# A change to a kernel

A Trainium2 kernel in raw Bass. Each change is traced through the code before it is run; then its result is given, and at the end why.

## The inputs

From the reference program:

~~~python
D_MODEL = 2048
BATCH = 1
SEQ = 256
DEPTH = 1
DEC_BATCH = 8
DEC_SEQ = 1
PAST_LEN = 2048
PAGE_SIZE = 128
HEAD_DIM = 64
N_HEADS_A = 16
N_KV_A = 2
G_A = N_HEADS_A // N_KV_A
N_HEADS_B = 16
D_A = N_HEADS_A * HEAD_DIM
D_B = N_HEADS_B * HEAD_DIM
D_MIX = D_A + D_B
D_IN = D_A + 2 * N_KV_A * HEAD_DIM + 3 * D_B
WINDOW_A = 128
DILATIONS = ((128, 1), (512, 4), (2048, 16))
WINDOW_B_MAX = 2048
ROT_DIM = HEAD_DIM // 4
ROPE_THETA = 500000.0
D_FF = 5632
CONV_W = 3
BLOCK = 128
EPS = 1e-6
NEG = -1e30
kernel_name = 'hymba_swa_sink_dilated_convffn_step'
_drawn_inputs = setup_inputs
def setup_inputs(seed: int = 0) -> dict:
    key = jax.random.key(seed)
    ks = jax.random.split(key, 24)
    def nrm(k, shape, scale):
        return jax.random.normal(k, shape, jnp.float32) * scale
    na = min(WINDOW_A, PAST_LEN)
    nbf = min(WINDOW_B_MAX, PAST_LEN)
    return {
        'x_prompt': nrm(ks[0], (BATCH, SEQ, D_MODEL), 1.0),
        'x_sample': nrm(ks[1], (DEC_BATCH, DEC_SEQ, D_MODEL), 1.0),
        'cache_a_k': nrm(ks[2], (DEPTH, DEC_BATCH, na, N_KV_A, HEAD_DIM), 1.0),
        'cache_a_v': nrm(ks[3], (DEPTH, DEC_BATCH, na, N_KV_A, HEAD_DIM), 1.0),
        'cache_b_k': nrm(ks[4], (DEPTH, DEC_BATCH, nbf, N_HEADS_B, HEAD_DIM), 1.0),
        'cache_b_v': nrm(ks[5], (DEPTH, DEC_BATCH, nbf, N_HEADS_B, HEAD_DIM), 1.0),
        'state_conv': nrm(ks[6], (DEPTH, DEC_BATCH, CONV_W - 1, D_FF), 1.0),
        'w_in': nrm(ks[7], (DEPTH, D_MODEL, D_IN), D_MODEL ** -0.5),
        'w_out': nrm(ks[8], (DEPTH, D_MIX, D_MODEL), D_MIX ** -0.5),
        'attn_sinks': nrm(ks[9], (DEPTH, N_KV_A, G_A), 0.5),
        'g_out_a': 1.0 + nrm(ks[10], (DEPTH, D_A), 0.05),
        'g_out_b': 1.0 + nrm(ks[11], (DEPTH, D_B), 0.05),
        'g_pre_mix': 1.0 + nrm(ks[12], (DEPTH, D_MODEL), 0.05),
        'g_post_mix': 1.0 + nrm(ks[13], (DEPTH, D_MODEL), 0.05),
        'g_pre_ffn': 1.0 + nrm(ks[14], (DEPTH, D_MODEL), 0.05),
        'g_post_ffn': 1.0 + nrm(ks[15], (DEPTH, D_MODEL), 0.05),
        'w_gate': nrm(ks[16], (DEPTH, D_MODEL, D_FF), D_MODEL ** -0.5),
        'w_up': nrm(ks[17], (DEPTH, D_MODEL, D_FF), D_MODEL ** -0.5),
        'conv_w': nrm(ks[18], (DEPTH, CONV_W, D_FF), CONV_W ** -0.5),
        'conv_b': nrm(ks[19], (DEPTH, D_FF), 0.02),
        'w_down': nrm(ks[20], (DEPTH, D_FF, D_MODEL), D_FF ** -0.5),
    }
def setup_inputs(seed=0):
    import zlib
    import numpy as np
    out = dict(_drawn_inputs(seed))
    spreads = {}
    factors = {'attn_sinks': 4.401, 'conv_b': 4.979}
    for name, (base, spread) in spreads.items():
        noise = np.random.default_rng([zlib.crc32(name.encode()), seed]).standard_normal(out[name].shape)
        drawn = base * np.exp(spread * noise) if base else spread * noise
        out[name] = __import__('jax').numpy.asarray(drawn.astype(out[name].dtype))
    for name, factor in factors.items():
        out[name] = (out[name] * factor).astype(out[name].dtype)
    return out
~~~

## The kernel

This version passes the check below. Parts that the changes do not touch are left out, as marked.

~~~python
from contextlib import ExitStack
import numpy as np
import concourse.bass as bass
from concourse import mybir
F32 = mybir.dt.float32
F32R = mybir.dt.float32r
ALU = mybir.AluOpType
ACT = mybir.ActivationFunctionType
AX = mybir.AxisListType
P = 128
D_MODEL, D_FF = 2048, 5632
HD, H_A, KV_A, H_B = 64, 16, 2, 16
SEQ, NDEC, PAST = 256, 8, 2048
TOK = SEQ + NDEC
# ... lines 15 to 18 left out
NEG = 1e30
MT = D_MODEL // P
OT = 8
FT = D_FF // P
CH = 1024
RING = 4
G_IN = 17
G_OUT = D_MODEL // 256
G_FF = D_FF // 256
N_IN, N_OUTA, N_OUTB, N_GU, N_DOWN = G_IN * 4, G_OUT * 2, G_OUT * 2, G_FF * 8, 2 * FT
# ... lines 29 to 35 stand in the diff
B_OUTB = STEPS
B_GU = B_OUTB + N_OUTB
B_DOWN = B_GU + N_GU
KEYS_B = 320
KB = KEYS_B + 1
KA = WINDOW_A + 1
KSPLIT_B = ((0, 128), (128, 256), (256, KB))
KSPLIT_A = ((0, 65), (65, KA))
C_GPM, C_GQM, C_GPF, C_GQF = 0, 16, 32, 48
C_GOUT = 64
C_CW = 80
# ... lines 47 to 51 left out
T_MA, T_MB, T_COS, T_SIN, T_MD = 0, 384, 768, 768 + TOK, 768 + 2 * TOK
N_TAB = T_MD + KB
# ... lines 54 to 59 left out
GROUPS = groups_in()
GI = {(kind, t): gi for gi, (kind, t, _) in enumerate(GROUPS)}
def q_group(T):
    return GI[("qB", T)] if T < 4 else GI[("qA", T - 4)]
def group_end(gi):
    return 4 * (gi + 1) if gi < G_IN else N_IN + 2 * (gi - G_IN + 1)
# ... lines 66 to 82 stand in the diff
    "aload": [63],
    "A": [57, 58, 59, 60, 61, 62, 63, 64, 65, 66, 67, 68, 69, 70, 71, 72],
    "aS": [70],
    "aT": [71],
    "aR": [74],
# ... lines 88 to 92 left out
def make_plan():
    plan = {n: [] for n in range(-1, N_ATT + 1)}
    add = lambda n, *s: plan[n].append(s)
    for gi in range(G_IN):
        add(4 * gi + 4, "evac", gi)
    for g in range(G_OUT):
        add(N_IN + 2 * g + 2, "evac", G_IN + g)
    add(2, "ss")
# ... lines 101 to 108 stand in the diff
            add(s0 + STEP["T"][t], "T", t, a)
# ... lines 110 to 122 stand in the diff
        add(STEP["W0"][j], "W", 0, j)
    add(STEP["ND0"][0], "ND", 0)
    add(53, "vtr", 4)
    add(54, "vdec")
# ... lines 127 to 142 left out
    return plan
PLAN = make_plan()
ORDER = {}
for _n in sorted(PLAN):
# ... lines 147 to 153 stand in the diff
    return MISC.index((kind,) + args)
class Line:
    def __init__(self, eng, sem):
        self.eng, self.sem, self.n, self.at = eng, sem, 0, 0
    def do(self, ins):
        ins.then_inc(self.sem, 1)
        self.n += 1
        return self.n
    def need(self, n):
        self.eng.wait_ge(self.sem, self.at + n)
    def step(self, ins):
        self.need(self.do(ins))
    def loop(self, i, per):
        self.at, self.start, self.per = i * per, self.n, per
    def end(self, trips):
        assert self.n - self.start == self.per
        self.at = 0
# ... lines 171 to 177 stand in the diff
            return ctx.enter_context(nc.semaphore(name))
        def sb(name, shape, dt=F32, into=ctx):
            return into.enter_context(nc.sbuf_tensor(name, shape, dt))
        xT = sb("xT", [P, MT, TOK])
# ... lines 182 to 185 left out
        ident = sb("ident", [P, P])
        ones = sb("ones", [P, P])
        eps = sb("eps", [P, 1])
        rB = sb("rB", [P, TOK])
# ... lines 190 to 196 left out
        with ExitStack() as att:
            def sa(name, shape, dt=F32):
                return sb(name, shape, dt, att)
            tab = sa("tab", [P, N_TAB])
            oBh = sa("oBh", [P, OT, TOK], F32R)
            oBl = sa("oBl", [P, OT, TOK], F32R)
            qs = sa("qs", [P, 2, 2, TOK])
            ks = sa("ks", [P, 2, 2, TOK])
# ... lines 205 to 212 stand in the diff
            vnA = sa("vnA", [P, 2, P])
            onat = sa("onat", [P, 2, OT * P])
            Sm = sa("Sm", [P, 2, 384])
            PT = sa("PT", [P, 2, 384])
            r1 = sa("r1", [P, 2, TOK])
            sh = sa("sh", [P, 2, TOK])
            junk = sh[:, :, 0:256]
# ... lines 220 to 228 stand in the diff
                KtA = sb("KtA", [P, NDEC, KA], F32, a2)
                VtA = sb("VtA", [65, 2, NDEC, P], F32, a2)
                aSc = sb("aSc", [65, 256], F32, a2)
# ... lines 232 to 241 stand in the diff
            gl = sb("gl", [P, FT, TOK], F32R, ffn)
            U = sb("U", [P, 2, NU], F32, ffn)
            cv = sb("cv", [P, 2, NU - 2], F32, ffn)
            ge = sb("ge", [P, 2, TOK], F32, ffn)
# ... lines 246 to 249 left out
        U_dec = U[:, :, SEQ + 2:NU].rearrange("p k (s c) -> p k s c", c=3)
        def per_head(c):
            return small[:, c:c + 16].rearrange("p (t b a) -> p t b a", t=2, b=2)
        mn, ll, es, rl = (per_head(c) for c in (0, 16, 32, 48))
# ... lines 254 to 260 stand in the diff
        x_landed = [sem(f"x_landed{c}") for c in range(4)]
        gains_landed, par_landed = sem("gains_landed"), sem("par_landed")
        tab_landed = sem("tab_landed")
# ... lines 264 to 271 left out
        evac_done = sem("evac_done")
        misc_ready = sem("misc_ready")
        misc_free = sem("misc_free")
# ... lines 275 to 280 left out
        o_taken = sem("o_taken")
        sinkarg_ready = sem("sinkarg_ready")
        sinkexp_ready = sem("sinkexp_ready")
# ... lines 284 to 294 stand in the diff
        od_sq = sem("od_sq")
# ... lines 296 to 302 stand in the diff
        x1_ready, h2h_ready, h2l_ready = sem("x1_ready"), sem("h2h_ready"), sem("h2l_ready")
        sum_ready = sem("sum_ready")
        rB_ready = sem("rB_ready")
# ... lines 306 to 322 left out
        def _(sp):
            def load(c, src):
                n, slot, _ = c
# ... lines 326 to 366 stand in the diff
            for c in range(1, 4):
                sp.dma_start(xT[:, 4 * c:4 * c + 4], d["x"][:, 4 * c:4 * c + 4]).then_inc(x_landed[c], 16)
                load(chunk(0, 0, 4, c), d["w_in"][GROUPS[0][2], c])
            sp.dma_start(par[:, C_CW:], d["par"][:, C_CW:]).then_inc(par_landed, 16)
            sp.dma_start(ident[:], d["ident"]).then_inc(tab_landed, 16)
# ... lines 372 to 379 stand in the diff
            with sp.Fori(0, G_FF) as i:
                for j in range(4):
                    load(chunk(B_GU, i, 8, j), d["w_gate"][i * 4 + j])
# ... lines 383 to 387 left out
            for jj in (0, 1, 5, 2, 3, 6, 4, 7):
                sp.wait_ge(out_ready[jj], 1)
                sp.dma_start(d["out_y"][:, 2 * jj:2 * jj + 2], yT[:, 2 * jj:2 * jj + 2]).then_inc(stored, 16)
            sp.wait_ge(stored, 16 * (MT // 2))
        @block.scalar
        def _(act):
            line = Line(act, act_line)
            def split(c):
# ... lines 396 to 399 left out
                nc.scalar.copy(wh[:, slot], raw[:, slot]).then_inc(hi_ready, 1)
            def free_misc(ins):
                ins.then_inc(misc_free, 1)
            def stage(kind, *a):
                if kind == "ss":
                    act.wait_ge(misc_ready, misc(kind, *a) + 1)
                    act.wait_ge(const_ready, 1)
                    free_misc(nc.scalar.activation(rms[:], ps[:, B_M, 0:TOK], ACT.Sqrt, bias=eps[:], scale=1.0 / D_MODEL))
                elif kind == "vtr":
                    T, = a
                    act.wait_ge(misc_ready, misc(kind, *a) + 1)
                    if 2 <= T < 4:
                        act.wait_ge(pv_ready, number("V", T - 2, 3))
                    if T == 4:
                        nc.scalar.copy(vnA[:], ps[:, B_M, 0:256].rearrange("p (b c) -> p b c", b=2)).then_inc(misc_free, 1)
                    else:
                        nc.scalar.copy(vn[:, T % 2], ps[:, B_M].rearrange("p (b c) -> p b c", b=2)).then_inc(misc_free, 1)
# ... lines 417 to 431 stand in the diff
                    p = n % 2
                    act.wait_ge(masked_ready, n)
                    line.do(nc.scalar.activation(Sm[:, p, 0:P], Sm[:, p, 0:P], ACT.Exp, scale=-1.0,
                                                 bias=mn[:, T % 2, 0, h:h + 1], accum_out=ll[:, T % 2, 0, h:h + 1]))
                    nc.scalar.activation(Sm[:, p, P:384], Sm[:, p, P:384], ACT.Exp, scale=-1.0,
                                         bias=mn[:, T % 2, 1, h:h + 1],
                                         accum_out=ll[:, T % 2, 1, h:h + 1]).then_inc(exp_ready, 1)
                elif kind == "T":
# ... lines 440 to 443 left out
                    nc.scalar.copy(PT[:, n % 2], ps[:, B_T, 0:384]).then_inc(pt_copied, 1)
# ... lines 445 to 448 left out
                elif kind == "aS":
                    act.wait_ge(misc_ready, misc(kind, *a) + 1)
                    line.do(nc.scalar.copy(aSc[0:65, 0:128], ps[0:65, B_M, 0:128]))
                    nc.scalar.copy(aSc[0:64, 128:256], ps[0:64, B_M, 128:256]).then_inc(misc_free, 1)
                elif kind == "aT":
                    act.wait_ge(a_min, 1)
                    nc.scalar.activation(aP[:], ps[:, B_M, 0:KA], ACT.Exp, scale=-1.0, bias=amn,
                                         accum_out=al).then_inc(misc_free, 1)
                    nc.scalar.activation(aes, aes, ACT.Exp).then_inc(a_exp, 1)
                elif kind == "aR":
# ... lines 459 to 480 stand in the diff
                    for b in range(2):
                        for c in range(2):
                            k = line.do(nc.scalar.activation(
# ... lines 484 to 489 left out
                    nc.scalar.activation(rm2, ss2, ACT.Sqrt, bias=eps[:], scale=1.0 / (OT * P)).then_inc(norm_a, 1)
                elif kind == "W":
                    X, j = a
                    act.wait_ge(misc_ready, misc(kind, *a) + 1)
                    dst = oBh[:, j, 0:SEQ] if X == 0 else hh[:, j, 0:SEQ]
                    nc.scalar.activation(dst, ps[:, B_M, 0:SEQ], ACT.Copy,
                                         scale=par[:, C_GOUT + 8 * X + j:C_GOUT + 8 * X + j + 1]).then_inc(oh_ready, 1)
                elif kind == "ND":
                    X, = a
                    act.wait_ge(od_sum, X + 1)
                    nc.scalar.activation(rd[:, 1], rd[:, 0], ACT.Sqrt, bias=eps[:], scale=1.0 / (OT * P)).then_inc(norm_a, 1)
                    act.wait_ge(od_gained, X + 1)
                    dst = oBh[:, :, SEQ:TOK] if X == 0 else hh[:, 0:OT, SEQ:TOK]
                    nc.scalar.copy(dst, od[:, 3]).then_inc(oh_ready, 1)
# ... lines 504 to 506 left out
            for j in range(MT):
                if j % 4 == 0:
                    act.wait_ge(x_landed[j // 4], 16)
                nc.scalar.activation(hh[:, j], xT[:, j], ACT.Copy,
                                     scale=par[:, C_GPM + j:C_GPM + j + 1]).then_inc(xh_ready, 1)
# ... lines 512 to 540 left out
            for jj in range(MT // 2):
                act.wait_ge(x1_ready, jj + 1)
                for j in (2 * jj, 2 * jj + 1):
                    nc.scalar.activation(hh[:, j], xT[:, j], ACT.Copy,
                                         scale=par[:, C_GPF + j:C_GPF + j + 1]).then_inc(h2h_ready, 1)
            def ffn_gate(i, first):
# ... lines 547 to 554 left out
                if first:
                    act.wait_ge(sum_ready, 2)
                    nc.scalar.activation(rms[:], ps[:, B_M, 0:TOK], ACT.Sqrt, bias=eps[:],
                                         scale=1.0 / D_MODEL).then_inc(norm_a, 1)
                act.wait_ge(u_ready, i + 1)
                for k in range(2):
                    nc.scalar.activation(cv[:, k], U[:, k, 0:NU - 2], ACT.Identity,
                                         scale=par[:, bass.ds(i * 2 + (C_CW + k), 1)],
# ... lines 563 to 592 left out
            nc.scalar.activation(rms[:], ps[:, 4, 0:TOK], ACT.Sqrt, bias=eps[:], scale=1.0 / D_MODEL).then_inc(norm_a, 1)
        @block.vector
        def _(dve):
# ... lines 596 to 601 left out
            def wide(x, n=2):
                return x.unsqueeze(1).to_broadcast([x.shape[0], n, x.shape[1]])
# ... lines 604 to 609 left out
            def evac(gi):
                dve.wait_ge(weights_used, group_end(gi))
                b = 2 * (gi % 2)
                src = ps[:, b:b + 2, 0:TOK]
                if gi >= G_IN:
                    g = gi - G_IN
                    V.tensor_copy(yT[:, 2 * g:2 * g + 2], src).then_inc(evac_done, 1)
                    return
                kind, t, _ = GROUPS[gi]
# ... lines 619 to 625 stand in the diff
                    line.do(V.tensor_copy(kdup[0:64, 1], kA[64:128]))
                    V.tensor_copy(kdup[64:128, 1], kA[64:128]).then_inc(evac_done, 1)
# ... lines 628 to 634 stand in the diff
                    line.step(rotate(qs[:, t % 2], src, 2, -SCALE))
                    kv = t // 2
                    for half in range(2):
# ... lines 638 to 641 left out
                        if half == 0:
                            line.do(ins)
                        else:
                            ins.then_inc(evac_done, 1)
# ... lines 646 to 660 stand in the diff
                elif kind == "ss":
                    dve.wait_ge(misc_free, misc(kind, *a) + 1)
                    dve.wait_ge(misc_ready, misc(kind, *a) + 1)
                    dve.wait_ge(tab_landed, 32)
                    dve.wait_ge(par_landed, 16)
                    line.do(V.tensor_scalar(sinkn, par[:, C_SINK:C_SINK + H_A + 1], -1.0, None, ALU.mult))
                    line.step(V.reciprocal(rB[:], rms[:]))
# ... lines 668 to 674 stand in the diff
                    p = n % 2
                    dve.wait_ge(scores_ready, n)
                    if n > 2:
# ... lines 678 to 685 left out
                    V.tensor_tensor_reduce(
                        out=Sm[:, p, P:384], in0=ps[:, B_S, P:384], in1=tab[:, m + P:m + 384], scale=1.0, scalar=init,
                        op0=ALU.add, op1=ALU.min, accum_out=mn[:, T % 2, 1, h:h + 1]).then_inc(masked_ready, 1)
                elif kind == "L":
# ... lines 690 to 692 left out
                    V.tensor_tensor(es[:, T % 2], mn[:, T % 2], wide(sk), ALU.add).then_inc(sinkarg_ready, 1)
                elif kind == "O":
# ... lines 695 to 697 left out
                    if T >= 4:
                        dve.wait_ge(misc_ready, misc("W", 0, 2 * (T - 4) + 1) + 1)
# ... lines 700 to 704 left out
                    for b in range(2):
                        ins = V.tensor_tensor(
# ... lines 707 to 713 left out
                elif kind == "aT":
                    dve.wait_ge(misc_ready, misc(kind, *a) + 1)
# ... lines 716 to 721 left out
                    V.tensor_scalar(aP[:], aP[:], ari, None, ALU.mult).then_inc(a_p, 1)
                elif kind == "aV":
                    dve.wait_ge(misc_ready, misc(kind, *a) + 1)
                    o = ps[:, B_M, 0:P].rearrange("p (s h) -> p s h", h=H_A)
                    for kv in range(2):
                        for half in range(2):
# ... lines 728 to 730 left out
                            if (kv, half) == (1, 1):
                                ins.then_inc(misc_free, 1)
                            else:
# ... lines 734 to 751 stand in the diff
                    V.tensor_scalar(bP[:], bP[:], bri, None, ALU.mult).then_inc(b_p, 1)
                elif kind == "N":
                    X, = a
                    dve.wait_ge(norm_a, 2 * X + 1)
# ... lines 756 to 762 left out
                elif kind == "W":
                    X, j = a
                    dve.wait_ge(oh_ready, number_oh(kind, *a))
                    hi = oBh[:, j, 0:SEQ] if X == 0 else hh[:, j, 0:SEQ]
                    lo = oBl[:, j, 0:SEQ] if X == 0 else hh[:, OT + j, 0:SEQ]
                    V.scalar_tensor_tensor(lo, ps[:, B_M, 0:SEQ], par[:, C_GOUT + 8 * X + j:C_GOUT + 8 * X + j + 1],
                                           hi.bitcast(F32), ALU.mult, ALU.subtract).then_inc(misc_free, 1)
# ... lines 770 to 776 stand in the diff
                    dve.wait_ge(misc_ready, misc(kind, *a) + 1)
                    V.tensor_reduce(rd[:, 0], ps[:, B_M, 0:OT * NDEC].rearrange("p (j s) -> p s j", s=NDEC),
                                    AX.X, ALU.add).then_inc(od_sum, 1)
                    dve.wait_ge(norm_a, 2 * X + 2)
# ... lines 781 to 783 left out
                    V.tensor_tensor(od[:, 3], od[:, 2], g, ALU.mult).then_inc(od_gained, 1)
                    dve.wait_ge(oh_ready, number_oh(kind, *a))
                    dve.wait_ge(od_gained, X + 1)
                    hi = oBh[:, :, SEQ:TOK] if X == 0 else hh[:, 0:OT, SEQ:TOK]
                    lo = oBl[:, :, SEQ:TOK] if X == 0 else hh[:, OT:2 * OT, SEQ:TOK]
                    V.tensor_tensor(lo, od[:, 3], hi.bitcast(F32), ALU.subtract).then_inc(misc_free, 1)
# ... lines 790 to 792 left out
            for j in range(MT):
                dve.wait_ge(xh_ready, j + 1)
                V.scalar_tensor_tensor(hl[:, j], xT[:, j], par[:, C_GPM + j:C_GPM + j + 1],
                                       hh[:, j].bitcast(F32), ALU.mult, ALU.subtract).then_inc(xl_ready, 1)
# ... lines 797 to 831 left out
            def ffn(i, first):
# ... lines 833 to 846 left out
                for tap in (1, 2):
                    for k in range(2):
                        ins = V.scalar_tensor_tensor(
# ... lines 850 to 873 left out
            for half in range(2):
# ... lines 875 to 880 left out
                for m in range(8):
                    dve.wait_ge(ysq2_ready, 8 * half + m + 1)
                    j = 8 * half + m
                    V.tensor_scalar(yT[:, j], ps[:, (m + 4) % 8, 0:TOK], par[:, C_GQF + j:C_GQF + j + 1], None,
                                    ALU.mult).then_inc(down_v, 1)
            dve.wait_ge(norm_a, 7)
            V.reciprocal(rB[:], rms[:]).then_inc(rB_ready, 1)
# ... lines 888 to 894 left out
        def _(pool):
            line = Line(pool, pool_line)
            G = nc.gpsimd
            def stage(kind, *a):
                if kind == "evac":
                    gi, = a
                    if gi >= G_IN:
                        return
                    what, t, _ = GROUPS[gi]
                    if what == "kvA":
                        pool.wait_ge(evac_done, gi + 1)
                        G.dma_start(d["out_ka"], kA[:]).then_inc(other_stored, 16)
                        G.dma_start(d["out_va"], vT[:, 0]).then_inc(v_stored, 16)
                    elif what == "kB":
                        pool.wait_ge(evac_done, gi + 1)
                        G.dma_start(d["out_kb"][t], ks[:, t % 2]).then_inc(kv_stored[t % 2], 16)
# ... lines 911 to 932 stand in the diff
                    G.tensor_copy(KtA[:, :, 64], kA[:, SEQ:TOK]).then_inc(aq_ready, 1)
# ... lines 934 to 939 stand in the diff
                                ALU.mult).then_inc(xsq_ready, 1)
            for n in range(N_ATT + 1):
                for s in PLAN[n]:
                    stage(*s)
            def clear_squares():
                G.memset(sqa[:], 0.0).then_inc(ysq_used, 1)
            def add_squares(c, k):
                pool.wait_ge(ysq_ready, k + (8 * c + 1))
                pool.wait_ge(ysq_used, k + (SUMS * c + 1))
                src = sq2 if c == 1 and k % 2 else sq[:]
                G.tensor_tensor(sqa[:], sqa[:], src, ALU.add).then_inc(ysq_used, 1)
            pool.wait_ge(misc_free, len(MISC))
# ... lines 952 to 958 left out
            for jj in range(OWN, MT // 2):
                y2 = yT[:, 2 * jj:2 * jj + 2]
                G.tensor_tensor(y2, y2, rB[:].unsqueeze(1).to_broadcast([P, 2, TOK]), ALU.mult).then_inc(yr_ready, 1)
# ... lines 962 to 1000 left out
        def _(pe):
# ... lines 1002 to 1018 left out
            def take_misc(kind, *a):
                n = misc(kind, *a)
                if n:
                    pe.wait_ge(misc_free, n)
            def stage(kind, *a):
                if kind == "ss":
                    pe.wait_ge(const_ready, 2)
                    for j in range(MT):
                        if j % 4 == 0:
# ... lines 1028 to 1042 stand in the diff
                    pe.wait_ge(evac_done, GI[("vB", T) if T < 4 else ("kvA", 0)] + 1)
                    take_misc(kind, *a)
                    w = 2 if T < 4 else 1
                    for b in range(2):
# ... lines 1047 to 1049 left out
                    ins.then_inc(misc_ready, 1)
                elif kind == "vdec":
                    take_misc(kind, *a)
                    nc.tensor.transpose(ps[0:NDEC, B_M, 0:P], vT[:, 0, SEQ:TOK], ident[:]).then_inc(misc_ready, 1)
                elif kind == "S":
                    T, h = a
                    n = number(kind, *a)
                    pe.wait_ge(evac_done, (GI[("kB", T)] if T < 4 else q_group(T)) + 1)
# ... lines 1058 to 1091 left out
                elif kind == "aS":
# ... lines 1093 to 1099 left out
                    ins.then_inc(misc_ready, 1)
                elif kind == "aT":
# ... lines 1102 to 1105 left out
                    ins.then_inc(misc_ready, 1)
                elif kind == "aR":
# ... lines 1108 to 1111 left out
                    ins.then_inc(misc_ready, 1)
                elif kind == "aV":
                    pe.wait_ge(VtA_full, 16)
                    take_misc(kind, *a)
                    for s in range(NDEC):
                        for c, (k0, k1) in enumerate(KSPLIT_A):
                            ins = nc.tensor.matmul(ps[:, B_M, H_A * s:H_A * s + H_A], VtA[0:k1 - k0, c, s],
# ... lines 1119 to 1130 stand in the diff
                    pe.wait_ge(onat_scaled, X + 1)
                    take_misc(kind, *a)
                    for b in range(2):
                        ins = nc.tensor.transpose(ps[:, B_M, P * b:P * b + P], onat[:, b, P * j:P * j + P], ident[:])
                    ins.then_inc(misc_ready, 1)
                elif kind == "ND":
                    X, = a
                    pe.wait_ge(od_sq, X + 1)
                    take_misc(kind, *a)
                    nc.tensor.matmul(ps[:, B_M, 0:OT * NDEC], ones[:], od[:, 1].rearrange("p j s -> p (j s)"),
                                     start=True, stop=True).then_inc(misc_ready, 1)
# ... lines 1142 to 1149 left out
            for n in range(N_ATT):
                if n < N_IN:
                    gi, c = n // 4, n % 4
                    if c == 0 and gi >= 2:
                        pe.wait_ge(evac_done, gi - 1)
# ... lines 1155 to 1227 left out
def shape_tables():
    tab = np.zeros((P, N_TAB), np.float32)
# ... lines 1230 to 1254 left out
    return np.array(sorted(dist, reverse=True))
def kernel(**inputs):
# ... lines 1257 to 1259 left out
    asc = np.ascontiguousarray
# ... lines 1261 to 1263 left out
    arrays = {
# ... lines 1265 to 1270 left out
    arrays["par"] = asc(np.concatenate([
# ... lines 1272 to 1274 left out
        st.reshape(P, FT * 2 * NDEC), np.broadcast_to(sinks, (P, H_A)), np.tile(sinks, NDEC)[:, None],
    ], axis=1))
# ... lines 1277 to 1280 left out
    for n in ("w_gate", "w_up"):
        w = v[n][0].reshape(4, 4, P, G_FF, 256)
        arrays[n] = asc(w.transpose(3, 0, 2, 1, 4)).reshape(4 * G_FF, P, CH)
    w = v["w_down"][0].reshape(FT, P, 2, CH)
    arrays["w_down"] = asc(w.transpose(2, 0, 1, 3)).reshape(2 * FT, P, CH)
    k = v["cache_a_k"][0].reshape(NDEC, WINDOW_A, P).transpose(2, 0, 1)
# ... lines 1287 to 1296 stand in the diff
    }
# ... lines 1298 to 1305 stand in the diff
    kb, vb = (r[n].transpose(3, 0, 2, 1).reshape(TOK, H_B, HD) for n in ("out_kb", "out_vb"))
    cv = r["out_conv"].transpose(1, 0, 2).reshape(D_FF, 2 + 2 * NDEC)
    last = SEQ - WINDOW_A
# ... lines 1309 to 1317 left out
~~~

## The check

Each version is built for the chip and then run in the instruction-level simulator with its race detector on. The run must end, and the outputs must be finite and agree with the reference within bounds. A version can fail by a data race, a semaphore race, a deadlock, NaN or inf, wrong values, a read of memory that it has not written, or a refusal by the build. The simulator fills memory that was never written with NaN and refuses most reads of bytes that still belong to an earlier tile. The race detector takes semaphore waits and drains, with what follows from them, as order. Queue order serves between TensorE's matmuls and transposes, except in the row-tile case below; on another engine it does not order a compute instruction's write after an earlier compute instruction's read, whatever the distance. It also counts as data races, when nothing orders them, two engines on one PSUM bank and 32-partition quadrant, reads included; two matmuls from different row tiles of one tiling mode into one bank and quadrant; and two Pool instructions in which different Q7 cores both read or both write the same 16 partitions, the cores being counted from each operand's start partition. A wait on an engine's compute instruction covers its earlier compute instructions. Most reads of SBUF or PSUM bytes last written under another tensor's name are refused, padding included.

## Change 1, to the kernel above

~~~diff
--- before.py
+++ after.py
@@ -29,7 +29,6 @@
 CHUNKS = N_IN + N_OUTA + N_OUTB + N_GU + N_DOWN
 SUMS = MT // 2
 OWN = 2
-AHEAD = 6
 OUT_V = 5
 STEPS = N_IN + N_OUTA
 N_ATT = STEPS
@@ -66,17 +65,13 @@
 STEP = {
     "T": [1, 1, 1, 1, 1, 1, 1, 1],
     "V": [2, 2, 2, 2, 2, 2, 2, 2],
-    "qI": [-3, 2],
-    "mul": [-2, 4],
-    "bS": [2, 6],
-    "bT": [3, 11],
-    "pO": [3, 11],
-    "pI": [3, 12],
-    "bM": [7, 15],
-    "bV": [8, 16],
+    "qsel": [-3, -3],
+    "vdx": [1],
+    "bS": [-2, 3],
+    "bR": [0, 5],
+    "bV": [3, 8],
     "gap": [3, 3, 3, 2],
     "s": [1, 2, 2, 1],
-    "qk": [-3],
     "N0": [59],
     "W0": [60, 61, 62, 62, 64, 65, 66, 67],
     "ND0": [67],
@@ -101,8 +96,8 @@
     for t in range(4):
         e = 12 * t + 12
         gap = STEP["gap"][t]
-        add(e + STEP["qk"][0], "qk", t)
         add(e + 1, "vtr", t)
+        add(e + STEP["vdx"][0], "vdx", t)
         for a in range(4):
             s0 = e + STEP["s"][t] + gap * a
             add(s0, "S", t, a)
@@ -110,13 +105,9 @@
             add(s0 + STEP["V"][t], "V", t, a)
         add(s0 + STEP["V"][t], "O", t)
         for v in range(2):
-            add(e + STEP["qI"][v], "qI", 2 * t + v)
-            add(e + STEP["mul"][v], "mul", 2 * t + v)
+            add(e + STEP["qsel"][v], "qsel", 2 * t + v)
             add(e + STEP["bS"][v], "bS", 2 * t + v)
-            add(e + STEP["bT"][v], "bT", 2 * t + v)
-            add(e + STEP["pO"][v], "pO", 2 * t + v)
-            add(e + STEP["pI"][v], "pI", 2 * t + v)
-            add(e + STEP["bM"][v], "bM", 2 * t + v)
+            add(e + STEP["bR"][v], "bR", 2 * t + v)
             add(e + STEP["bV"][v], "bV", 2 * t + v)
     add(STEP["N0"][0], "N", 0)
     for j in range(OT):
@@ -147,7 +138,7 @@
     for _s in PLAN[_n]:
         ORDER.setdefault(_s[0], []).append(_s[1:])
 MISC = [s for n in sorted(PLAN) for s in PLAN[n]
-        if s[0] in ("ss", "qk", "vtr", "vdec", "aS", "aT", "aR", "aV", "W", "ND", "bT")]
+        if s[0] in ("ss", "vtr", "vdx", "vdec", "aS", "aT", "aR", "aV", "W", "ND", "bS", "bR", "bV")]
 def number(kind, *args):
     return ORDER[kind].index(args) + 1
 def misc(kind, *args):
@@ -171,7 +162,7 @@
         self.n = self.start + trips * self.per
 def number_oh(kind, *args):
     return [s for n in sorted(PLAN) for s in PLAN[n] if s[0] in ("W", "ND")].index((kind,) + args) + 1
-def build(nc, d, q_dram, p_dram):
+def build(nc, d):
     ctx = ExitStack()
     with ctx:
         def sem(name):
@@ -205,8 +196,9 @@
             vT = sa("vT", [P, 2, TOK])
             vn = sa("vn", [P, 2, 2, 256])
             vdec = sa("vdec", [NDEC, P])
-            qk = sa("qk", [NDEC, 512])
-            vself = sa("vself", [P, 4, 2, NDEC])
+            v8 = sa("v8", [NDEC, 256])
+            Qsel = sa("Qsel", [P, 2, 260])
+            pT = sa("pT", [P, 384])
             qA = sa("qA", [P, NDEC, H_A])
             kA = sa("kA", [P, TOK])
             kdup = sa("kdup", [P, KV_A, TOK])
@@ -220,9 +212,8 @@
             small = sa("small", [P, 128])
             od = sa("od", [P, 4, OT, NDEC])
             rd = sa("rd", [P, 3, NDEC])
-            bSc = sa("bSc", [P, 48])
-            bSm = sa("bSm", [16, KB])
-            bP = sa("bP", [16, KB])
+            bSm = sa("bSm", [P, KB])
+            bP = sa("bP", [P, KB])
             with ExitStack() as a2:
                 xsq = sb("xsq", [P, MT, TOK], F32, a2)
             with ExitStack() as a2:
@@ -232,10 +223,8 @@
                 aP = sb("aP", [P, KA], F32, a2)
                 aPT = sb("aPT", [65, 256], F32, a2)
             with ExitStack() as a2:
-                Kd = sb("Kd", [P, 3, NDEC, P], F32, a2)
-                qb = sb("qb", [P, NDEC, P], F32, a2)
-                Vd = sb("Vd", [P, NDEC, KB], F32, a2)
-                Pb = sb("Pb", [P, NDEC, KB], F32, a2)
+                Kt = sb("Kt", [P, 2, NDEC, KB], F32, a2)
+                Vk = sb("Vk", [P, 3, NDEC, P], F32, a2)
         NU = SEQ + 2 + 3 * NDEC
         with ExitStack() as ffn:
             gh = sb("gh", [P, FT, TOK], F32R, ffn)
@@ -254,7 +243,7 @@
         ss4 = small[:, 64:68].rearrange("p (b c) -> p b c", b=2)
         ss2, rm2, ri2 = small[:, 68:70], small[:, 70:72], small[:, 72:74]
         amn, al, aes, ari = (small[:, c:c + 1] for c in (74, 75, 76, 77))
-        bmn, bl, bri = (small[0:16, c:c + 1] for c in (78, 79, 80))
+        bmn, bl, bri = (small[:, c:c + 1] for c in (78, 79, 80))
         sinkn = small[:, 82:82 + H_A + 1]
         ps = ctx.enter_context(nc.psum_tensor("ps", [P, 8, 512], F32))
         B_S, B_T, B_O, B_M = 4, 5, 6, 7
@@ -284,11 +273,9 @@
         kv_stored = [sem(f"kv_stored{c}") for c in range(2)]
         v_stored = sem("v_stored")
         KtA_landed, VtA_landed, VtA_full = sem("KtA_landed"), sem("VtA_landed"), sem("VtA_full")
-        Kd_landed, Kd_full, Vd_landed = sem("Kd_landed"), sem("Kd_full"), sem("Vd_landed")
-        q_out, qb_landed, p_out, Pb_landed = sem("q_out"), sem("qb_landed"), sem("p_out"), sem("Pb_landed")
-        kq_ready = sem("kq_ready")
-        bS_ready, bV_ready = sem("bS_ready"), sem("bV_ready")
-        vp_ready = sem("vp_ready")
+        Kt_landed = [sem(f"Kt_landed{c}") for c in range(2)]
+        Vk_landed, Vk_full = sem("Vk_landed"), sem("Vk_full")
+        qsel_ready = sem("qsel_ready")
         norm_a = sem("norm_a")
         onat_scaled = sem("onat_scaled")
         oh_ready = sem("oh_ready")
@@ -296,7 +283,6 @@
         od_sum = sem("od_sum")
         od_gained = sem("od_gained")
         aq_ready = sem("aq_ready")
-        zero_ready = sem("zero_ready")
         a_min, a_exp, a_p = sem("a_min"), sem("a_exp"), sem("a_p")
         b_exp, b_p = sem("b_exp"), sem("b_p")
         ysq_ready, ysq_used = sem("ysq_ready"), sem("ysq_used")
@@ -326,41 +312,6 @@
                 if not isinstance(n, int) or n >= RING:
                     sp.wait_ge(lo_ready, n - (RING - 1))
                 sp.dma_start(raw[:, slot], src).then_inc(raw_landed[slot], 16)
-            def stage(kind, *a):
-                if kind == "ss":
-                    sp.wait_ge(misc_ready, misc("ss") + 1)
-                    sp.wait_ge(zero_ready, 1)
-                    load_K(0)
-                    load_V(0)
-                elif kind == "bS" and a[0] + 1 < OT:
-                    load_K(a[0] + 1)
-                elif kind == "bM" and a[0] + 1 < OT:
-                    load_V(a[0] + 1)
-                elif kind == "qI":
-                    u, = a
-                    t, v = u // 2, u % 2
-                    sp.wait_ge(misc_free, misc("qk", t) + 1)
-                    sp.dma_start(Kd[64:65, 2], qk[:, 256 + P * v:256 + P * v + P]).then_inc(Kd_full, 16)
-                    sp.wait_ge(q_out, 16 * (t + 1))
-                    sp.dma_start(qb[:], q_dram[t, :, P * v:P * v + P].unsqueeze(0).to_broadcast([P, NDEC, P])
-                                 ).then_inc(qb_landed, 16)
-                elif kind == "pI":
-                    u, = a
-                    sp.wait_ge(p_out, 16 * (u + 1))
-                    if u:
-                        sp.wait_ge(bV_ready, u)
-                    for h in range(2):
-                        src = p_dram[u].rearrange("(s h) k -> h s k", h=2)[h].unsqueeze(0)
-                        sp.dma_start(Pb[64 * h:64 * h + 64], src.to_broadcast([64, NDEC, KB])).then_inc(Pb_landed, 16)
-            def load_K(u):
-                if u:
-                    sp.wait_ge(bS_ready, u)
-                sp.dma_start(Kd[:, 0:2], d["kb"][u, :, 0:2]).then_inc(Kd_landed, 16)
-                sp.dma_start(Kd[0:64, 2], d["kb"][u, 0:64, 2]).then_inc(Kd_landed, 16)
-            def load_V(u):
-                if u:
-                    sp.wait_ge(vp_ready, u)
-                sp.dma_start(Vd[:, :, 0:KEYS_B], d["vb"][u]).then_inc(Vd_landed, 16)
             sp.dma_start(par[:, 0:C_CW], d["par"][:, 0:C_CW]).then_inc(gains_landed, 16)
             sp.dma_start(xT[:, 0:4], d["x"][:, 0:4]).then_inc(x_landed[0], 16)
             load(chunk(0, 0, 4, 0), d["w_in"][GROUPS[0][2], 0])
@@ -372,8 +323,6 @@
             sp.dma_start(tab[:], d["tab"]).then_inc(tab_landed, 16)
             for n in range(4, N_IN):
                 load(chunk(n, 0, 4, 0), d["w_in"][GROUPS[n // 4][2], n % 4])
-                for s in PLAN.get(n - AHEAD, ()):
-                    stage(*s)
             with sp.Fori(0, (N_OUTA + N_OUTB) // 4) as i:
                 for j in range(4):
                     load(chunk(N_IN, i, 4, j), d["w_out"][i * 4 + j])
@@ -417,15 +366,12 @@
                 elif kind == "vdec":
                     act.wait_ge(misc_ready, misc(kind) + 1)
                     nc.scalar.copy(vdec[:], ps[0:NDEC, B_M, 0:P]).then_inc(misc_free, 1)
-                elif kind == "qk":
+                elif kind == "vdx":
                     t, = a
                     act.wait_ge(misc_ready, misc(kind, *a) + 1)
                     if t:
-                        act.wait_ge(q_out, 16 * t)
-                        act.wait_ge(Kd_full, 16 * 2 * t)
-                    nc.scalar.copy(qk[:], ps[0:NDEC, B_M]).then_inc(misc_free, 1)
-                    act.wait_ge(misc_free, misc(kind, *a) + 1)
-                    act.dma_start(q_dram[t], qk[:, 0:256]).then_inc(q_out, 16)
+                        act.wait_ge(Vk_full, 16 * 2 * t)
+                    nc.scalar.copy(v8[:], ps[0:NDEC, B_M, 0:256]).then_inc(misc_free, 1)
                 elif kind == "S":
                     T, h = a
                     n = number(kind, *a)
@@ -459,22 +405,24 @@
                     act.wait_ge(misc_ready, misc(kind, *a) + 1)
                     line.do(nc.scalar.copy(aPT[0:65, 0:128], ps[0:65, B_M, 0:128]))
                     nc.scalar.copy(aPT[0:64, 128:256], ps[0:64, B_M, 128:256]).then_inc(misc_free, 1)
-                elif kind == "bT":
+                elif kind == "bS":
                     u, = a
                     act.wait_ge(misc_free, misc(kind, *a) + 1)
+                    if u:
+                        act.wait_ge(misc_ready, misc("bR", u - 1) + 1)
                     nc.scalar.activation(bP[:], bSm[:], ACT.Exp, scale=-1.0, bias=bmn, accum_out=bl).then_inc(b_exp, 1)
-                elif kind == "pO":
-                    u, = a
-                    act.wait_ge(b_p, u + 1)
-                    act.dma_start(p_dram[u], bP[:]).then_inc(p_out, 16)
+                elif kind == "bR":
+                    act.wait_ge(misc_ready, misc(kind, *a) + 1)
+                    line.do(nc.scalar.copy(pT[:, 0:256], ps[:, B_M, 0:256]))
+                    nc.scalar.copy(pT[0:65, 256:384], ps[0:65, B_M, 256:384]).then_inc(misc_free, 1)
                 elif kind == "bV":
                     u, = a
-                    act.wait_ge(vp_ready, u + 1)
-                    for s in range(NDEC):
-                        ins = nc.scalar.activation(Pb[:, s], Pb[:, s], ACT.Identity, accum_out=od[:, 0, u, s:s + 1])
-                        if s < NDEC - 1:
+                    act.wait_ge(misc_ready, misc(kind, *a) + 1)
+                    for h in range(2):
+                        ins = nc.scalar.copy(od[64 * h:64 * h + 64, 0, u], ps[64 * h:64 * h + 64, B_M, h:h + 15:2])
+                        if h == 0:
                             line.do(ins)
-                    ins.then_inc(bV_ready, 1)
+                    ins.then_inc(misc_free, 1)
                 elif kind == "N":
                     X, = a
                     act.wait_ge(o_taken, 4 * X + 4)
@@ -619,7 +567,7 @@
                 if kind == "kvA":
                     line.step(rotate(kA[:].unsqueeze(1), src[:, 0:1], 1, 1.0))
                     dve.wait_ge(v_stored, 16 * 4)
-                    dve.wait_ge(misc_ready, misc("vtr", 3) + 1)
+                    dve.wait_ge(misc_ready, misc("vdx", 3) + 1)
                     line.do(V.tensor_tensor(vT[:, 0], src[:, 1], rB[:], ALU.mult))
                     line.do(V.tensor_copy(kdup[0:64, 0], kA[0:64]))
                     line.do(V.tensor_copy(kdup[64:128, 0], kA[0:64]))
@@ -628,7 +576,7 @@
                 elif kind == "qB":
                     if t >= 2:
                         dve.wait_ge(scores_ready, number("S", t - 2, 3))
-                        dve.wait_ge(misc_ready, misc("qk", t - 2) + 1)
+                        dve.wait_ge(qsel_ready, 3 * (2 * t - 2))
                     rotate(qs[:, t % 2], src, 2, -SCALE).then_inc(evac_done, 1)
                 elif kind == "qA":
                     dve.wait_ge(scores_ready, number("S", t + 2, 3))
@@ -646,15 +594,14 @@
                 elif kind == "kB":
                     if t >= 2:
                         dve.wait_ge(scores_ready, number("S", t - 2, 3))
-                        dve.wait_ge(misc_ready, misc("qk", t - 2) + 1)
+                        dve.wait_ge(qsel_ready, 3 * (2 * t - 2))
                         dve.wait_ge(kv_stored[t % 2], 16)
                     rotate(ks[:, t % 2], src, 2, 1.0).then_inc(evac_done, 1)
                 else:
                     if t:
                         dve.wait_ge(v_stored, 16 * t)
-                        dve.wait_ge(misc_ready, misc("vtr", t - 1) + 1)
-                    line.step(V.tensor_tensor(vT[:], src, wide(rB[:]), ALU.mult))
-                    V.tensor_copy(vself[:, t], vT[:, :, SEQ:TOK]).then_inc(evac_done, 1)
+                        dve.wait_ge(misc_ready, misc("vdx", t - 1) + 1)
+                    V.tensor_tensor(vT[:], src, wide(rB[:]), ALU.mult).then_inc(evac_done, 1)
             def stage(kind, *a):
                 if kind == "evac":
                     evac(*a)
@@ -668,7 +615,6 @@
                     line.do(V.tensor_tensor(tab[:, T_COS:T_COS + TOK], tab[:, T_COS:T_COS + TOK], rB[:], ALU.mult))
                     line.do(V.tensor_tensor(tab[:, T_SIN:T_SIN + TOK], tab[:, T_SIN:T_SIN + TOK], rB[:], ALU.mult))
                     line.step(V.memset(qA[:], 0.0))
-                    V.memset(Kd[64:128, 2], 0.0).then_inc(zero_ready, 1)
                 elif kind == "S":
                     T, h = a
                     n = number(kind, *a)
@@ -734,18 +680,11 @@
                                 line.do(ins)
                 elif kind == "bS":
                     u, = a
-                    dve.wait_ge(kq_ready, u + 1)
-                    if u:
-                        dve.wait_ge(misc_ready, misc("bT", u - 1) + 1)
-                    V.tensor_reduce(bSc[:], Kd[:].rearrange("p c s (h e) -> p (c s h) e", h=2), AX.X,
-                                    ALU.add).then_inc(bS_ready, 1)
-                elif kind == "bT":
-                    u, = a
                     dve.wait_ge(misc_ready, misc(kind, *a) + 1)
                     if u:
-                        dve.wait_ge(p_out, 16 * u)
+                        dve.wait_ge(b_exp, u)
                     V.tensor_tensor_reduce(
-                        out=bSm[:], in0=ps[0:16, B_M, 0:KB], in1=tab[0:16, T_MD:T_MD + KB], scale=1.0, scalar=NEG,
+                        out=bSm[:], in0=ps[:, B_M, 0:KB], in1=tab[:, T_MD:T_MD + KB], scale=1.0, scalar=NEG,
                         op0=ALU.add, op1=ALU.min, accum_out=bmn).then_inc(misc_free, 1)
                     dve.wait_ge(b_exp, u + 1)
                     line.step(V.reciprocal(bri, bl))
@@ -770,7 +709,7 @@
                 elif kind == "ND":
                     X, = a
                     if X == 0:
-                        dve.wait_ge(bV_ready, OT)
+                        dve.wait_ge(misc_free, misc("bV", OT - 1) + 1)
                     else:
                         dve.wait_ge(misc_free, misc("aV") + 1)
                     V.tensor_tensor(od[:, 1], od[:, 0], od[:, 0], ALU.mult).then_inc(od_sq, 1)
@@ -911,22 +850,40 @@
                     elif what == "vB":
                         pool.wait_ge(evac_done, gi + 1)
                         G.dma_start(d["out_vb"][t], vT[:]).then_inc(v_stored, 16)
-                elif kind == "mul":
+                elif kind == "ss":
+                    pool.wait_ge(misc_ready, misc(kind) + 1)
+                    load_K(0)
+                    load_V(0)
+                    load_K(1)
+                elif kind == "qsel":
                     u, = a
-                    pool.wait_ge(Kd_landed, 32 * (u + 1))
-                    pool.wait_ge(Kd_full, 16 * (u + 1))
-                    pool.wait_ge(qb_landed, 16 * (u + 1))
-                    G.tensor_tensor(Kd[:], Kd[:], qb[:].unsqueeze(1).to_broadcast([P, 3, NDEC, P]),
-                                    ALU.mult).then_inc(kq_ready, 1)
-                elif kind == "bM":
+                    t, v = u // 2, u % 2
+                    pool.wait_ge(Kt_landed[v], 16 * (t + 1))
+                    pool.wait_ge(evac_done, GI[("kB", t)] + 1)
+                    G.tensor_copy(Kt[:, v, :, KEYS_B], ks[:, t % 2, v, SEQ:TOK]).then_inc(qsel_ready, 1)
+                    place = Qsel[:, v].rearrange("p (q r) -> p q r", q=2)
+                    q2 = qs[:, t % 2, v, SEQ:TOK].rearrange("p (q j) -> p q j", q=2)
+                    for h in range(2):
+                        G.tensor_copy(place[64 * h:64 * h + 64, :, h:h + 97:32],
+                                      q2[64 * h:64 * h + 64]).then_inc(qsel_ready, 1)
+                elif kind == "bS":
                     u, = a
-                    pool.wait_ge(Vd_landed, 16 * (u + 1))
-                    pool.wait_ge(evac_done, GI[("vB", u // 2)] + 1)
-                    line.step(G.tensor_copy(Vd[:, :, KEYS_B], vself[:, u // 2, u % 2]))
-                    pool.wait_ge(Pb_landed, 32 * (u + 1))
-                    G.tensor_tensor(Pb[:], Pb[:], Vd[:], ALU.mult).then_inc(vp_ready, 1)
+                    if u + 2 < OT:
+                        pool.wait_ge(misc_ready, misc(kind, *a) + 1)
+                        load_K(u + 2)
+                elif kind == "vdx":
+                    t, = a
+                    pool.wait_ge(misc_free, misc(kind, *a) + 1)
+                    load_vself(2 * t)
+                elif kind == "bV":
+                    u, = a
+                    if u + 1 < OT:
+                        pool.wait_ge(misc_ready, misc(kind, *a) + 1)
+                        load_V(u + 1)
+                        if u % 2 == 0:
+                            load_vself(u + 1)
                 elif kind == "aload":
-                    pool.wait_ge(bV_ready, OT)
+                    pool.wait_ge(misc_ready, misc("bV", OT - 1) + 1)
                     G.dma_start(KtA[:], d["ka"]).then_inc(KtA_landed, 16)
                     G.dma_start(VtA[0:64], d["va"]).then_inc(VtA_landed, 16)
                     pool.wait_ge(KtA_landed, 16)
@@ -934,6 +891,15 @@
                     pool.wait_ge(VtA_landed, 16)
                     pool.wait_ge(misc_free, misc("vdec") + 1)
                     G.dma_start(VtA[64:65, 0], vdec[:]).then_inc(VtA_full, 16)
+            def load_K(u):
+                G.dma_start(Kt[:, u % 2], d["kb"][u]).then_inc(Kt_landed[u % 2], 16)
+            def load_V(u):
+                G.dma_start(Vk[:, 0:2], d["vb"][u, :, 0:2]).then_inc(Vk_landed, 16)
+                G.dma_start(Vk[0:64, 2], d["vb"][u, 0:64, 2]).then_inc(Vk_landed, 16)
+            def load_vself(u):
+                v = u % 2
+                G.dma_start(Vk[64:65, 2], v8[:, P * v:P * v + P]).then_inc(Vk_full, 16)
+            G.memset(Qsel[:], 0.0)
             for c in range(4):
                 pool.wait_ge(x_landed[c], 16)
                 G.tensor_tensor(xsq[:, 4 * c:4 * c + 4], xT[:, 4 * c:4 * c + 4], xT[:, 4 * c:4 * c + 4],
@@ -1028,15 +994,12 @@
                             pe.wait_ge(xsq_ready, j // 4 + 1)
                         ins = nc.tensor.matmul(ps[:, B_M, 0:TOK], ones[:], xsq[:, j], start=j == 0, stop=j == MT - 1)
                     ins.then_inc(misc_ready, 1)
-                elif kind == "qk":
+                elif kind == "vdx":
                     t, = a
-                    pe.wait_ge(tab_landed, 32)
-                    pe.wait_ge(evac_done, GI[("kB", t)] + 1)
+                    pe.wait_ge(evac_done, GI[("vB", t)] + 1)
                     take_misc(kind, *a)
-                    for c, src in enumerate((qs, ks)):
-                        for m in range(2):
-                            ins = nc.tensor.transpose(ps[0:NDEC, B_M, 256 * c + P * m:256 * c + P * m + P],
-                                                      src[:, t % 2, m, SEQ:TOK], ident[:])
+                    for m in range(2):
+                        ins = nc.tensor.transpose(ps[0:NDEC, B_M, P * m:P * m + P], vT[:, m, SEQ:TOK], ident[:])
                     ins.then_inc(misc_ready, 1)
                 elif kind == "vtr":
                     T, = a
@@ -1119,12 +1082,34 @@
                                                    aPT[0:k1 - k0, P * c + H_A * s:P * c + H_A * s + H_A],
                                                    start=c == 0, stop=c == 1)
                     ins.then_inc(misc_ready, 1)
-                elif kind == "bT":
-                    pe.wait_ge(bS_ready, a[0] + 1)
+                elif kind == "bS":
+                    u, = a
+                    pe.wait_ge(qsel_ready, 3 * (u + 1))
+                    take_misc(kind, *a)
+                    v = u % 2
+                    for q in range(2):
+                        for j in range(4):
+                            ins = nc.tensor.matmul(ps[32 * j:32 * j + 32, B_M, 0:KB],
+                                                   Qsel[:, v, P * q + 32 * j:P * q + 32 * j + 32],
+                                                   Kt[:, v, 4 * q + j], start=q == 0, stop=q == 1)
+                    ins.then_inc(misc_ready, 1)
+                elif kind == "bR":
+                    u, = a
+                    pe.wait_ge(b_p, u + 1)
                     take_misc(kind, *a)
                     for c, (k0, k1) in enumerate(KSPLIT_B):
-                        ins = nc.tensor.transpose(ps[0:16, B_M, k0:k1], bSc[0:k1 - k0, 16 * c:16 * c + 16],
-                                                  ident[0:k1 - k0, 0:k1 - k0])
+                        ins = nc.tensor.transpose(ps[0:k1 - k0, B_M, P * c:P * c + P], bP[:, k0:k1], ident[:])
+                    ins.then_inc(misc_ready, 1)
+                elif kind == "bV":
+                    u, = a
+                    pe.wait_ge(Vk_landed, 32 * (u + 1))
+                    pe.wait_ge(Vk_full, 16 * (u + 1))
+                    take_misc(kind, *a)
+                    for s in range(NDEC):
+                        r = 32 * (s % 4) + 2 * (s // 4)
+                        for c, (k0, k1) in enumerate(KSPLIT_B):
+                            ins = nc.tensor.matmul(ps[:, B_M, 2 * s:2 * s + 2], Vk[0:k1 - k0, c, s],
+                                                   pT[0:k1 - k0, P * c + r:P * c + r + 2], start=c == 0, stop=c == 2)
                     ins.then_inc(misc_ready, 1)
                 elif kind == "W":
                     X, j = a
@@ -1287,10 +1272,11 @@
     arrays["ka"] = asc(np.concatenate([k[:, :, 0:64], np.zeros((P, NDEC, 1), np.float32), k[:, :, 64:]], axis=2))
     arrays["va"] = asc(v["cache_a_v"][0].reshape(NDEC, 2, 64, P).transpose(2, 1, 0, 3))
     rows = PAST - rows_b_dist()
-    k = v["cache_b_k"][0][:, rows].reshape(NDEC, KEYS_B, OT, P)
+    k = v["cache_b_k"][0][:, rows].reshape(NDEC, KEYS_B, OT, P).transpose(2, 3, 0, 1)
+    arrays["kb"] = asc(np.concatenate([k, np.zeros((OT, P, NDEC, 1), np.float32)], axis=3))
+    k = v["cache_b_v"][0][:, rows].reshape(NDEC, KEYS_B, OT, P)
     k = np.concatenate([k, np.zeros((NDEC, 384 - KEYS_B, OT, P), np.float32)], axis=1)
-    arrays["kb"] = asc(k.reshape(NDEC, 3, P, OT, P).transpose(3, 2, 1, 0, 4))
-    arrays["vb"] = asc(v["cache_b_v"][0][:, rows].reshape(NDEC, KEYS_B, OT, P).transpose(2, 3, 0, 1))
+    arrays["vb"] = asc(k.reshape(NDEC, 3, P, OT, P).transpose(3, 2, 1, 0, 4))
     outs = {
         "out_y": (P, MT, TOK), "out_ka": (P, TOK), "out_va": (P, TOK),
         "out_kb": (4, P, 2, TOK), "out_vb": (4, P, 2, TOK), "out_conv": (P, FT, 2 + 2 * NDEC),
@@ -1298,8 +1284,7 @@
     nc = bacc.Bacc("TRN2", target_bir_lowering=False, num_devices=1)
     d = {n: nc.dram_tensor("in_" + n, a.shape, F32, kind="ExternalInput").ap() for n, a in arrays.items()}
     d.update({n: nc.dram_tensor(n, s, F32, kind="ExternalOutput").ap() for n, s in outs.items()})
-    build(nc, d, nc.dram_tensor("q_dram", (4, NDEC, 256), F32, kind="Internal").ap(),
-          nc.dram_tensor("p_dram", (OT, 16, KB), F32, kind="Internal").ap())
+    build(nc, d)
     r = run_bass_kernel_spmd(nc, [{"in_" + n: a for n, a in arrays.items()}], core_ids=[0]).results[0]
     y = r["out_y"].transpose(2, 1, 0).reshape(TOK, D_MODEL)
     ka, va = r["out_ka"].T.reshape(TOK, KV_A, HD), r["out_va"].T.reshape(TOK, KV_A, HD)
~~~

### Trace

1. The hunks in order.
- `AHEAD`, the SP `stage` with its loads, `q_dram` and `p_dram` go.
- `STEP` and the plan replace qI, mul, bT, pO, pI, bM, qk by `qsel`, `vdx`, `bS`, `bR`, `bV`; `vdx`, `bS`, `bR`, `bV` use bank `B_M`.
- New tensors: `v8`, `Qsel` [P, 2, 260], `pT`, `Kt`, `Vk`. `bSm`, `bP`, `bmn`, `bl`, `bri` grow to 128 partitions.
- New semaphores: `Kt_landed[0..1]`, `Vk_landed`, `Vk_full`, `qsel_ready`.
- ACT: copy to `v8`, exp, copies to `pT` and `od`.
- DVE: new waits in `evac`, masked reduce in `bS`, the `Kd` memset removed.
- Pool: `load_K`, `load_V`, `load_vself`, `qsel` copies, `G.memset(Qsel[:], 0.0)`.
- PE: `vdx` transposes, `bS` matmuls, `bR` transposes, `bV` matmuls.
- Host: `kb` and `vb` swap layouts.

2. Plan steps. With e = 12t + 12, t = 0 gives qsel(0), qsel(1) at 9, bS(0) 10, bR(0) 12, vdx(0) 13, bV(0) and bS(1) 15, bR(1) 17, bV(1) 20. For t = 1: qsel 21, bS(2) 22. For t = 3: qsel 45, bS(6) 46, vdx(3) 49, bV(7) 56. Evac of group gi is at 4gi + 4. `groups_in` is left out; these offsets fit qB, kB, vB as groups 3t, 3t + 1, 3t + 2 (kB(0) at 8, vB(0) at 12).

3. Is `Qsel` cleared before the copies write it? `G.memset(Qsel[:], 0.0)` carries no `then_inc`. The next Pool instruction is the first `xsq` square, which increments `xsq_ready`. PE `ss` waits on `xsq_ready` and increments `misc_ready`. Pool `ss` waits `misc_ready >= misc("ss") + 1` before any `qsel`. A wait on an engine's compute instruction covers its earlier compute instructions, so the memset precedes the copies.

4. Indices of `Qsel`. `place` splits 260 into q = 2 by r = 130. The slice `h:h + 97:32` gives h, h + 32, h + 64, h + 96, matching j = 4 of `q2`. The flat column is 130q + 32j + h = 128q + 32j + 2q + h. PE takes `Qsel[:, v, P * q + 32 * j : +32]`, so sample s = 4q + j, head h sits at local column 2q + h. The output row is 32j + 2q + h, and `bV` reads `r = 32 * (s % 4) + 2 * (s // 4)`, plus h. For s = 7, r = 98 and the flat column is 130 + 96 = 226 = 128 + 98. The two agree.

5. Do consecutive Pool instructions in `qsel` collide across Q7 cores? The check counts two Pool instructions in which different cores both read or both write the same 16 partitions, cores counted from each operand's start partition.
- `G.tensor_copy(Kt[:, v, :, KEYS_B], ks[...])` starts at 0: core k reads and writes partitions 16k to 16k + 15.
- The h = 0 copy starts at 0: cores 0 to 3 on partitions 0 to 63, the same mapping.
- The h = 1 copy has `q2[64:128]` and `place[64:128]`, both starting at 64: core 0 reads and writes partitions 64 to 79, core 3 partitions 112 to 127.

The `Kt` copy reads partitions 64 to 79 with core 4 and writes them with core 4; the h = 1 copy does both with core 0. Between them stands no Pool wait. The Trainium skill, "GPSIMD Engine Reference", warns that consecutive Pool instructions are no barrier between cores, since each core starts its next share when its own is done. The tensors differ (`Kt` and `Qsel`, `ks` and `qs`), but the rule is stated on partitions, not bytes. The pair meets the rule at step 9, on the first trip and on every schedule. Pairs that a wait orders, such as the memset, do not count. The printed Pool compute of the passing version starts at partition 0 throughout, so this pattern is new.

6. Reuse of `Qsel` and `Kt`. qsel(2) rewrites slot 0 after `Kt_landed[0] >= 32`. That load follows the Pool wait on `misc_ready` of bS(0), which covers the PE reads of both. qsel(3) needs `Kt_landed[1] >= 32`, loaded after bS(1). Each semaphore has one DMA in flight. The DMA writes column 320 as zero and the copy overwrites it after landing. `Kt` overlays `xsq`, whose last reader is PE `ss`, waited on before `load_K(0)`. `aload` waits for bV(7), which follows bS(7) on PE.

7. `qsel_ready` counts three per u: 3, 6, up to 24. PE waits 3(u + 1); DVE waits 6 at t = 2 and 12 at t = 3, the end of qsel(2t − 3), the last Pool reader of that `qs` and `ks` slot. All increments come from one engine in order.

8. PSUM flags in `bS`. Each j writes its own quadrant; `start` at q = 0 clears only that quadrant, and q = 1 adds with zero columns elsewhere. The Trainium skill, "PSUM — Partial Sum Buffer", states that groups in different quadrants of one bank are independent. Width 321 fits a bank. Whether the builder accepts an fp32 output at partition 96 is not shown. Unused rows hold 0 plus the `T_MD` table; its fill on partitions 16 to 127 is in `shape_tables`, left out.

9. `bR` and `bV`. The third transpose writes 65 partitions at columns 256 to 383, and ACT copies exactly `[0:65, 256:384]`; `bV` reads `pT[0:65]` for c = 2. `Vk[0:64, 2]` comes from `load_V`, row 64 from `load_vself`. Each s group closes before the next `start`, so cleared bits harm nothing. `h:h + 15:2` yields 8 columns 2s + h. All PE operands start at partition 0, one row tile.

10. `Vk` semaphores. `Vk_landed` is awaited at 32(u + 1), and the next pair starts only after bV(u). `Vk_full`: vself(0) at step 13, vself(1) after bV(0), vself(2) at 25 after the Pool waited for bV(1) at 20. ACT waits 32t before rewriting `v8`: 32 at t = 1, 96 at t = 3. vself(2t) is issued only after that copy, so no other increment meets the wait.

11. `bSm`, `bP`, `bl`. DVE `bS(u)` waits `b_exp >= u`, and its own `b_p` write of u − 1 precedes it through bR(u − 1) and the misc chain. ACT waits for bR(u − 1) before rewriting `bP`. `pT` is rewritten after PE bR(u + 1), which follows bV(u). In step 15, bV(0) precedes bS(1) in plan order on every engine, so no cycle forms.

12. Weighing. Semaphores, indices and written ranges close. The open fault is step 5: the `Kt` copy from partition 0 and the h = 1 copy from partition 64 run unordered on Pool. A build refusal of the 32-column matmuls is possible and would come earlier, but no printed line shows it. A pass remains if the detector needs the same bytes. The version is expected to fail with a data race at qsel(0).

Verdict before the run: it fails with a data race (chance of passing: 36 in 100).

### Result

The version failed with a data race.

~~~text
RaceCondition: Serialization hazard (Pool instruction with Q7 core 4 reading SBUF partitions 64-79 then Pool instruction with Q7 core 0 reading SBUF partitions 64-79): the earlier instruction is Pool instruction #16 and engine Pool is only synchronized with Pool instructions through #10 when the current instruction issues; two Q7 cores both reading, or both writing, the same 16 SBUF partitions at the same time can corrupt data and hang the Pool engine (seen on trn2 hardware). Make the Pool engine wait for the earlier instruction's completion before it issues the current one.
Earlier instruction:
I-2532 :  PL TensorCopy wait:S[evac_done]>=2 out=[dt.float32@Kt_set+320:[[5136, 128], [321, 8]]] in=[dt.float32@ks_set+256:[[1056, 128], [1, 8]]]  update:S[qsel_ready]++1
Current instruction:
I-2534 :  PL TensorCopy out=[dt.float32@Qsel_set+33281:[[520, 64], [130, 2], [32, 4]]] in=[dt.float32@qs_set+67840:[[1056, 64], [1, 8]]]  update:S[qsel_ready]++1
~~~

## Trying a fix

Step 5 found this: #16 is the `Kt` copy reading `ks` 64-79 with core 4, and the current `Qsel` copy (h = 1) reads `qs` there with core 0. The reverse pair, h = 1 of qsel(0) before qsel(1)'s `Kt` copy, needs a Pool wait too.

~~~diff
--- before.py
+++ after.py
@@ -861,8 +861,12 @@
                     pool.wait_ge(Kt_landed[v], 16 * (t + 1))
                     pool.wait_ge(evac_done, GI[("kB", t)] + 1)
+                    if u:
+                        pool.wait_ge(qsel_ready, 3 * u)
                     G.tensor_copy(Kt[:, v, :, KEYS_B], ks[:, t % 2, v, SEQ:TOK]).then_inc(qsel_ready, 1)
                     place = Qsel[:, v].rearrange("p (q r) -> p q r", q=2)
                     q2 = qs[:, t % 2, v, SEQ:TOK].rearrange("p (q j) -> p q j", q=2)
                     for h in range(2):
+                        if h:
+                            pool.wait_ge(qsel_ready, 3 * u + 2)
                         G.tensor_copy(place[64 * h:64 * h + 64, :, h:h + 97:32],
                                       q2[64 * h:64 * h + 64]).then_inc(qsel_ready, 1)
~~~

The wait for 3u + 2 orders the h = 1 copy behind the `Kt` copy, and the wait for 3u orders the next `Kt` copy behind h = 1. Both counts come from earlier Pool instructions alone, so no cycle or count changes. The build now evidently accepts the 32-column matmuls. What remains is a hidden fault: `T_MD` on partitions above 15 rests on the left-out `shape_tables`, and the later `bR` and `bV` stages have not run. Chance of passing: 77 in 100.

The patched version passed the check.

The pass confirms both waits together; they were not tried apart, and the patched version was not run on a chip. Both are completion waits inside Pool, so they cure the fault. The count 3u + 2 also holds the h = 1 copy behind the h = 0 copy, whose cores work on other partitions. The left-out `T_MD` rows that the forecast doubted gave outputs within bounds.

## Why change 1 failed

The rule comes from the check: two Pool instructions in which different Q7 cores both read, or both write, the same 16 partitions need a wait or an explicit drain that orders them, the cores being counted from each operand's start partition. Before the change, the printed Pool compute started at partition 0 throughout, so each core kept to its own 16 partitions. The message reports corruption and hangs seen on trn2. The Trainium skill, "GPSIMD Engine Reference", confirms that consecutive Pool instructions are no barrier between cores.

The trace in hindsight. Step 5 decided it. It missed a second unordered pair, the h = 1 copy of `qsel(0)` against the `Kt` copy of `qsel(1)`, which the patched version also orders. Step 2 rested on the left-out `groups_in`, step 8 on the left-out `shape_tables`, and step 5's last sentence on printed Pool lines alone. The doubts are settled for this check: the build accepted the fp32 output at partition 96, and the patched version, with the same matmuls and table reads, gave finite, correct values in the simulator.

To carry over. When a change adds or moves a GpSimd compute instruction, or removes a wait between two of them, and the operands do not all start at the same partition, compare its core-to-partition mapping with the Pool instructions before and after it, the next trip's included. Where different cores both read, or both write, the same 16 partitions, even of different tensors, look for an explicit Pool drain between them or a Pool wait that the earlier instruction's completion must precede, directly or through a chain of waits on other engines.
